# Decoder block: gated convolution, paged stick-breaking attention, gated feed-forward network

A Trainium2 kernel in Tile, and a series of changes to it. Each change is traced through the code, then its result is given.

The first phase accumulates the input projections on the TensorEngine from high and low float32r halves made by `split`, while VectorE, ScalarE and GpSimd run a 31-tap convolution and the generator `conv_norm`. The second phase runs two interleaved streams of 48 attention steps plus paged sample attention inside `tc.manual_schedule`, with queries in the `Q` buffers, scores in PSUM and cache pages in six `kv` slots. The third phase projects nine token tiles with the eight `w_out` tiles in `WO`, normalizes them, and runs the feed-forward products over operands stored in `X`. Pools give each tag a fixed number of slots, and once these are all taken a later tile of the tag gets a slot only after all accesses of an earlier one have ended. Dependencies between engines are derived from the access history of each buffer.

## The inputs

The reference program's inputs, by name, type and shape:

~~~text
x_prompt: float32 [1, 1024, 1024]
x_sample: float32 [8, 8, 1024]
cache_k: float32 [1, 160, 128, 8, 64]
cache_v: float32 [1, 160, 128, 8, 64]
state_conv: float32 [1, 8, 30, 512]
state_ffn: float32 [1, 8, 2, 2816]
page_table: int32 [8, 16]
c_prompt: float32 [1, 1024]
c_sample: float32 [8, 1024]
w_ada: float32 [1, 1024, 6144]
b_ada: float32 [1, 6144]
w_in: float32 [1, 1024, 2560]
sb_bias: float32 [1, 8]
w_dw: float32 [1, 31, 512]
b_dw: float32 [1, 512]
cln_g: float32 [1, 512]
cln_b: float32 [1, 512]
gn_sb: float32 [1, 512]
gn_conv: float32 [1, 512]
w_out: float32 [1, 1024, 1024]
ln1_g: float32 [1, 1024]
ln1_b: float32 [1, 1024]
w_up: float32 [1, 1024, 5632]
w_fdw: float32 [1, 3, 2816]
b_fdw: float32 [1, 2816]
w_down: float32 [1, 2816, 1024]
ln2_g: float32 [1, 1024]
ln2_b: float32 [1, 1024]
~~~

## The kernel

This version passes the check below. Parts that the changes do not touch are left out, as marked.

~~~python
from contextlib import ExitStack
import numpy as np
import concourse.bass as bass
import concourse.tile as tile
from concourse import mybir
F32 = mybir.dt.float32
F32R = mybir.dt.float32r
BF = mybir.dt.bfloat16
I32 = mybir.dt.int32
AF = mybir.ActivationFunctionType
OP = mybir.AluOpType
PSUM = bass.MemoryType.PSUM
DRAM = bass.MemoryType.DRAM
D = 1024
TP = 1024
TS = 64
T = TP + TS
KT = 8
NFF = 22
ALPHA = 2.0 ** 0.25
EPS = 1e-5
CH = ((0, 384), (384, 768), (768, T))
CHA = ((0, 378), (378, 756), (756, T))
NPG = 16
QC = 256
BK = 126
NEG = -1e30
NB = 272
NW = 12
KVB = 6
NPT = (0, 10, 10, 10)
ADAN = 2
NCV = 9
NPV = 5
NORMN = 2
SOFF = 2
MERGE = tuple(range(2, 30, 3))
PREP = 2
ENG = (mybir.EngineType.PE, mybir.EngineType.Activation, mybir.EngineType.DVE)
GROUPS = ((0, 8), (8, 15), (15, NFF))
CST = {}
# ... lines 42 to 46 left out
NCST = _at
VEC = {}
# ... lines 49 to 54 left out
NVEC = _at
# ... lines 56 to 58 left out
    def put(n, a):
        c[:a.shape[0], CST[n][0]:CST[n][1]] = a
# ... lines 61 to 76 left out
def body(nc, tc, d):
    V, A, G, PE, SY = nc.vector, nc.scalar, nc.gpsimd, nc.tensor, nc.sync
    class Open:
        def __init__(self, **kw):
            kw.setdefault("bufs", 1)
            kw.setdefault("reuse_waits", "tile")
            self.cm = tc.tile_pool(**kw)
            self.p = self.cm.__enter__()
        def tile(self, shape, dt, name, bufs=None, tag=None):
            return self.p.tile(shape, dt, name=name, tag=tag or name, **({"bufs": bufs} if bufs else {}))
        def close(self):
            self.cm.__exit__(None, None, None)
# ... lines 89 to 98 left out
    def raw(shape, dt=F32):
        return rawp.tile(shape, dt, "raw", bufs=3)
    vec = per.tile([128, NVEC], F32, "vec")
    SY.dma_start(vec, d["vec"])
    def vc(n, i=0, j=None, k=1):
        a = VEC[n][0] + i
        return vec[:, a:a + (k if j is None else j - i)]
    cst = csp.tile([128, NCST], F32, "cst")
    cs = csp.tile([128, KT, 32], F32, "cs")
    cin = csp.tile([128, KT, 9], F32, "cin")
    SY.dma_start(cin, d["cT"])
    def ck(n):
        return cst[:, CST[n][0]:CST[n][1]]
    epsc = per.tile([128, 1], F32, "epsc")
# ... lines 113 to 116 left out
    mod = per.tile([128, 4, KT, 9], F32, "mod")
    ident = per.tile([128, 128], F32, "ident")
    qscr = drp.tile([4, 128, T], F32, "qscr")
    vscr = drp.tile([4, 127, 9, 128], F32, "vscr")
    gscr = drp.tile([9, 2, D], F32, "gscr")
    cscr = drp.tile([128, 4, T], F32, "cscr")
    fscr = drp.tile([128, 4, NFF, 256], F32, "fscr")
    fsscr = drp.tile([128, NFF, TS], F32, "fsscr")
    xscr = drp.tile([T, D], F32, "xscr")
    psA = Open(name="psA", space=PSUM)
    HH = hpool.tile([128, KT, T], F32R, "HH")
    HL = hpool.tile([128, KT, T], F32R, "HL")
    catt = catp.tile([128, 4, T], F32, "catt")
    ring = [0]
    XB = 4
    xdma = []
    def ada_unit(st, j):
        P = psA.tile([128, 512], F32, "pa", bufs=1)
# ... lines 135 to 147 left out
        ps = stp.tile([128, 256], F32, "ps", bufs=2)
        V.tensor_copy(ps, P[:, 0:256])
        if st < 2:
            Q = psA.tile([128, 2, 16], F32, "pb", bufs=1)
# ... lines 152 to 159 left out
        else:
            Q = psA.tile([128, 256], F32, "pb", bufs=1)
            PE.matmul(Q[0:9, :], vc("s9", 0, 9), ps, start=True, stop=True)
            br = stp.tile([9, 2, 128], F32, "br", bufs=2)
            SY.dma_start(br, d["bg"][:, 128 * j:128 * j + 128].unsqueeze(0).to_broadcast([9, 2, 128]))
            V.scalar_tensor_tensor(br, Q[0:9, :].rearrange("p (v c) -> p v c", v=2), 1.0, br, op0=OP.add, op1=OP.add)
            G.dma_start(gscr[:, :, 128 * j:128 * j + 128], br)
    def split(x, hi, lo):
        A.activation(hi, x, AF.Copy)
        V.tensor_sub(lo, x, hi)
    def make_h(j):
        x = stp.tile([128, T], F32, "xT", bufs=XB)
        xdma.append(SY.dma_start(x, d["xT"][:, j, :]).ins)
        V.tensor_scalar(x[:, 0:TP], x[:, 0:TP], mod[:, 1, j, 0:1], mod[:, 0, j, 0:1], op0=OP.mult, op1=OP.add)
        xs = x[:, TP:T].rearrange("p (b t) -> p b t", t=8)
        V.tensor_tensor(xs, xs, mod[:, 1, j, 1:9].unsqueeze(2).to_broadcast([128, 8, 8]), op=OP.mult)
        V.tensor_tensor(xs, xs, mod[:, 0, j, 1:9].unsqueeze(2).to_broadcast([128, 8, 8]), op=OP.add)
        split(x, HH[:, j, :], HL[:, j, :])
    def wsplit(src, pool, bufs, after=None):
        r = raw([128, 1024])
        with ExitStack() as es:
            if after is not None:
                es.enter_context(tc.issue_after(after))
            SY.dma_start(r, src)
        h = pool.tile([128, 1024], F32R, "whi", bufs=bufs)
        l = pool.tile([128, 1024], F32R, "wlo", bufs=bufs)
        split(r, h, l)
        return h, l
    def split_pair(src, pool, name, bufs, r=None):
        if r is None:
            r = raw([128, D])
        SY.dma_start(r, src)
        w = pool.tile([128, 2, D], F32R, name, bufs=bufs)
        split(r, w[:, 0], w[:, 1])
        return w
    def mm_kt(ps, w, kt, XH, XL, CH, chunks=(0, 1, 2)):
        h, l = w
        for wt, xt, first, last in ((h, XH, True, False), (h, XL, False, False), (l, XH, False, True)):
            for c in chunks:
                a, b = CH[c]
                PE.matmul(ps[:, c, 0:b - a], wt[:, 128 * kt:128 * kt + 128], xt[:, kt, a:b],
                          start=first and kt == 0, stop=last and kt == KT - 1)
    def win_load(m):
        return wsplit(d["w_in"][m], wsp, 2, xdma[-1] if len(xdma) == KT else None)
    def pso():
        return psA.tile([128, 3, 512], F32, "po", bufs=2)
    cv = cvp.tile([128, 4, T], F32, "cv")
    ups, uss, ubuf = [], [], []
    UW = 30 + TP + 8 * 38
    def glu(c, pg, pa):
        sg = stp.tile([128, T], F32, "st", bufs=3)
        if c % 2 == 0:
            ubuf.append(upp.tile([128, 2, UW], F32, "u", bufs=2))
# ... lines 213 to 219 left out
        for i, (a, b) in enumerate(CHA):
            e = min(b, TP)
            V.tensor_mul(up[:, 30 + a:30 + e], pa[:, i, 0:e - a], sg[:, a:e])
        a = CHA[2][0]
        V.tensor_mul(us[:, :, 30:38], pa[:, 2, TP - a:T - a].rearrange("p (b t) -> p b t", t=8),
                     sg[:, TP:T].rearrange("p (b t) -> p b t", t=8))
        ups.append(up)
        uss.append(us)
        G.dma_start(d["conv_p"][:, c, :], up[:, TP:TP + 30])
        G.dma_start(d["conv_s"][:, c], us[:, :, 8:38])
    convq, poolq = [], []
    def conv(c):
        for k in range(31):
            (poolq if k < NPT[c] else convq).append((c, k))
    def conv_some(n, m):
        for _ in range(min(m, len(poolq))):
            c, k = poolq.pop(0)
            w, op, src = vc("w_dw", c * 31 + k), cv[:, c, 0:TP], ups[c][:, k:k + TP]
            if k == 0:
                A.activation(op, src, AF.Identity, bias=vc("b_dw", c), scale=w)
            else:
                t = stp.tile([128, T], F32, "q", bufs=XB, tag="xT")
                A.activation(t[:, 0:TP], src, AF.Copy, scale=w)
                G.tensor_tensor(op, op, t[:, 0:TP], op=OP.add)
        for _ in range(min(n, len(convq))):
            c, k = convq[0]
            if any(q[0] == c for q in poolq):
                break
            convq.pop(0)
            os = cv[:, c, TP:T].rearrange("p (b t) -> p b t", t=8)
            if k == 0 or k == NPT[c]:
                V.tensor_scalar(os, uss[c][:, :, 0:8], vc("w_dw", c * 31), vc("b_dw", c), op0=OP.mult, op1=OP.add)
                for i in range(1, NPT[c]):
                    V.scalar_tensor_tensor(os, uss[c][:, :, i:i + 8], vc("w_dw", c * 31 + i), os, op0=OP.mult, op1=OP.add)
            w, op, src = vc("w_dw", c * 31 + k), cv[:, c, 0:TP], ups[c][:, k:k + TP]
            if k == 0:
                V.tensor_scalar(op, src, w, vc("b_dw", c), op0=OP.mult, op1=OP.add)
            else:
                V.scalar_tensor_tensor(op, src, w, op, op0=OP.mult, op1=OP.add)
                V.scalar_tensor_tensor(os, uss[c][:, :, k:k + 8], w, os, op0=OP.mult, op1=OP.add)
    def proj_out(ps, dst, scale):
        st = stp.tile([128, T], F32, "st", bufs=3)
        for i, (a, b) in enumerate(CHA):
            A.activation(st[:, a:b], ps[:, i, 0:b - a], AF.Copy, scale=scale)
        G.dma_start(dst, st)
        return st
    def v_natural(p, st):
        vb = stp.tile([128, 9, 128], F32, "vb", bufs=1)
# ... lines 268 to 270 left out
        vn = stp.tile([128, 9, 128], F32, "vnA", bufs=1)
        for g0 in range(0, 9, 4):
            t = psA.tile([128, 4, 128], F32, "pb", bufs=1)
            n = min(4, 9 - g0)
            rk = 127 if n == 4 else 17
            for i in range(n):
                PE.transpose(t[0:rk, i, :], vb[:, g0 + i, 0:rk], ident)
            A.activation(vn[0:rk, g0:g0 + n, :], t[0:rk, 0:n, :], AF.Copy)
        G.dma_start(vscr[p, 0:127, 0:8], vn[0:127, 0:8])
        G.dma_start(vscr[p, 0:17, 8], vn[0:17, 8])
    def tmp():
        return stp.tile([128, T], F32, "q", bufs=XB, tag="xT")
    def mean(parts, n):
        m = psA.tile([128, 512], F32, "m", bufs=1, tag="pa")
        PE.matmul(m[:, 0:n], ck("o512"), parts[:, 0:n], start=True, stop=True)
        return m
    def square_mean(a, b):
        n = b - a
        q = tmp()
        A.activation(q[:, 0:n], cv[:, 0, a:b], AF.Square)
        for c in range(1, 4):
            q2 = tmp()
            A.activation(q2[:, 0:n], cv[:, c, a:b], AF.Square)
            G.tensor_tensor(q[:, 0:n], q[:, 0:n], q2[:, 0:n], op=OP.add)
        r = tmp()
        lnexp(r[:, 0:n], mean(q, n)[:, 0:n])
        return r
    def conv_norm():
        for (a, b) in CHA:
            n = b - a
            q = tmp()
            G.tensor_tensor(q[:, 0:n], cv[:, 0, a:b], cv[:, 1, a:b], op=OP.add)
            for c in range(2, 4):
                G.tensor_tensor(q[:, 0:n], q[:, 0:n], cv[:, c, a:b], op=OP.add)
            m = mean(q, n)
            for c in range(4):
                V.tensor_sub(cv[:, c, a:b], cv[:, c, a:b], m[:, 0:n])
            yield
            r = square_mean(a, b)
            for c in range(4):
                V.tensor_mul(cv[:, c, a:b], cv[:, c, a:b], r[:, 0:n])
            yield
        sil = []
        for c in range(4):
            sil.append(A.activation(cv[:, c, :], cv[:, c, :], AF.Silu, bias=vc("cln_b", c), scale=vc("cln_g", c)))
        with tc.issue_after(sil[-1].ins):
            pre[0] = A.preload_act_table_set(NLE).ins
        yield
        for (a, b) in CHA:
            n = b - a
            r = square_mean(a, b)
            for c in range(4):
                V.scalar_tensor_tensor(cv[:, c, a:b], cv[:, c, a:b], vc("gn_conv", c), r[:, 0:n],
                                       op0=OP.mult, op1=OP.mult)
            G.dma_start(cscr[:, :, a:b], cv[:, :, a:b])
            yield
    w0, w1 = None, None
    p0, p1 = pso(), pso()
    for j in range(KT):
        ada_unit_first = ada_unit(0, j) if j else None
# ... lines 331 to 334 left out
        make_h(j)
        mm_kt(p0, w0, j, HH, HL, CHA)
        mm_kt(p1, w1, j, HH, HL, CHA)
    with tc.issue_after(xdma[-1]):
        SY.dma_start(cst, d["cst"])
    V.tensor_copy(ident, ck("ident"))
    identb = csp.tile([128, 128], BF, "identb")
    V.tensor_copy(identb, ck("ident"))
    maskb = csp.tile([128, 128], BF, "maskb")
    V.tensor_copy(maskb, ck("maskq"))
    bcol = csp.tile([128, 8], F32, "bcol")
    bhi = csp.tile([128, 8], F32R, "bhi")
    blo = csp.tile([128, 8], F32, "blo")
    V.tensor_copy(bhi, vc("sbk", 0, 8))
    V.tensor_sub(blo, vc("sbk", 0, 8), bhi)
    V.tensor_scalar(bcol, bhi, ck("rowhi"), None, op0=OP.mult)
    V.scalar_tensor_tensor(bcol, blo, ck("rowlo"), bcol, op0=OP.mult, op1=OP.add)
    onesr = csp.tile([128, QC], F32, "onesr")
    V.memset(onesr, 1.0)
    glu(0, p0, p1)
    conv(0)
    adaq = [(1, j) for j in range(KT)] + [(2, j) for j in range(KT)]
    def mtile(m):
        w = win_load(m)
        p = pso()
        for kt in range(KT):
            mm_kt(p, w, kt, HH, HL, CHA)
        for _ in range(ADAN):
            if adaq:
                ada_unit(*adaq.pop(0))
        if convq or len(ups) < 4:
            conv_some(NCV, NPV)
        else:
            with tc.high_priority():
                for _ in range(NORMN):
                    next(norm, None)
        return p
    for c in range(1, 4):
        pg = mtile(16 + c)
# ... lines 374 to 376 left out
    NLE = "natural_log_exp_and_others"
    pre = [tc.keep_in_program_order(A.preload_act_table_set(NLE)).ins]
    def act(out, in_, f, **kw):
        with tc.issue_after(pre[0]):
            A.activation(out, in_, f, **kw)
    def lnexp(out, in_):
        act(out, in_, AF.Ln, bias=epsc)
        act(out, out, AF.Exp, scale=-0.5)
    def key_tiles(pool, name, bufs, tag):
        r = []
        for n in ("S", "H"):
            t = pool.tile([128, 2 * UW if pool is upp else 18 * 128], F32R, f"K{n}{name}", bufs=bufs, tag=tag or f"K{n}{name}")
            r.append(t[:, 0:18 * 128].rearrange("p (e b k) -> p e b k", e=2, b=9))
        KS, KH = r
        for t in (KS, KH):
            V.tensor_copy(t[:, :, :, 0], zc[:, 0:18].rearrange("p (a b) -> p a b", a=2))
        for e in range(2):
            O = slice(64 * (1 - e), 64 * (1 - e) + 64)
            A.activation(KH[O, e], ck("colmask")[O].unsqueeze(1).to_broadcast([64, 9, 128]), AF.Copy)
        return KS, KH
    def prep_keys(KS, KH, kf):
        for e in range(2):
            R = slice(64 * e, 64 * e + 64)
            O = slice(64 * (1 - e), 64 * (1 - e) + 64)
# ... lines 401 to 410 left out
    def prep0():
        keys[0] = key_tiles(upp, "0", 2, "u")
        kf, qf = catt[:, 2, 0:TP], catt[:, 3, 0:TP]
        SY.dma_start(kf, d["kT"][0, :, 0:TP])
        SY.dma_start(qf, qscr[0, :, 0:TP])
        for _ in prep_keys(*keys[0], kf):
            pass
        pairs[0] = [qf, None, *keys[0]]
    zc = per.tile([128, 24], F32, "zc")
    V.memset(zc, 0.0)
    norm = conv_norm()
    for p in range(4):
# ... lines 423 to 425 left out
        if p == PREP:
            prep0()
    while adaq:
        ada_unit(*adaq.pop(0))
    conv_some(len(convq), len(poolq))
    for _ in norm:
        pass
    for p in (psA, stp, hpool, wsp, cvp):
        p.close()
    psB = Open(name="psB", space=PSUM)
    kvp = Open(name="kvp")
    smp = Open(name="smp")
    bp = Open(name="bp")
    scr = psB.tile([128, 2, 512], F32, "scr")
    avt = psB.tile([128, 2, 2, 128], F32, "av")
    accs = psB.tile([128, 2, QC], F32, "acc")
    av, avT = avt[:, 0], avt[:, 1]
    Q0 = [[r[:, i] for i in range(2)] for r in (raw([128, 2, 2, QC], F32R) for x in range(2))]
    Q = [[[bp.tile([128, 2, QC], F32R, f"Q{n}{x}{i}") for n in "SL"] for i in range(2)] for x in range(2)]
    tots = bp.tile([128, 2, QC], F32, "tot")
    def values(p):
        vn = bp.tile([127, 9, 128], F32, "vn", bufs=2)
        SY.dma_start(vn[:, 0:8], vscr[p, :, 0:8])
        SY.dma_start(vn[0:17, 8], vscr[p, 0:17, 8])
        return vn
    pairs[0][1] = values(0)
    keys[1] = key_tiles(bp, "1", 1, None)
    def prep_pair(p):
        kf, qf = raw([128, TP]), raw([128, TP])
        SY.dma_start(kf, d["kT"][p, :, 0:TP])
        SY.dma_start(qf, qscr[p, :, 0:TP])
        pairs[p] = [qf, values(p), *keys[p % 2]]
        yield from prep_keys(*keys[p % 2], kf)
    class Step:
        pass
    chunks = [[(p, c) for p in range(4) for c in cs_] for cs_ in ((3, 0), (2, 1))]
    steps = [[], []]
    for x in range(2):
        for j, (p, qc) in enumerate(chunks[x]):
            top = (QC * qc + QC - 1) // BK
            for b in range(top, -1, -1):
                t = Step()
                t.x, t.p, t.qc, t.b, t.j, t.first, t.last = x, p, qc, b, j, b == top, b == 0
                t.q0, t.k0 = QC * qc, BK * b
                t.c0, t.c1 = max(0, t.k0 - t.q0), min(t.k0 + BK - t.q0, QC)
                t.rk = 127 if b < 8 else 17
                t.tot = tots[32 * (2 * (j % 2) + x):32 * (2 * (j % 2) + x) + 1, :, t.c0:]
                steps[x].append(t)
    NS = len(steps[0])
    def q_prep(x, j):
        p, qc = chunks[x][j]
        qf = pairs[p][0]
        qs, ql = Q[x][j % 2] if j else Q0[x]
        q0, q1 = QC * qc, QC * qc + QC
        for e in range(2):
            R = slice(64 * e, 64 * e + 64)
            O = slice(64 * (1 - e), 64 * (1 - e) + 64)
            V.tensor_copy(qs[R, e], qf[R, q0:q1])
            V.tensor_copy(qs[O, e], qs[R, e])
            if j:
                G.tensor_tensor(ql[R, e], qf[R, q0:q1], qs[R, e], op=OP.subtract)
                G.tensor_scalar(ql[O, e], onesr[O], bcol[O, 2 * p + e:2 * p + e + 1], None, op0=OP.mult)
            else:
                V.tensor_sub(ql[R, e], qf[R, q0:q1], qs[R, e])
                A.activation(ql[O, e], onesr[O], AF.Copy, scale=bcol[O, 2 * p + e:2 * p + e + 1])
        G.memset(tots[32 * (2 * (j % 2) + x):32 * (2 * (j % 2) + x) + 1], 0.0)
    def qk(t):
        _, _, KS, KH = pairs[t.p]
        qs, ql = Q[t.x][t.j % 2] if t.j else Q0[t.x]
        rk, c0, c1, b = t.rk, t.c0, t.c1, t.b
        t.zt = psB.tile([128, 2, QC], F32, "z", bufs=4)
        for e in range(2):
            z = t.zt[0:rk, e, c0:]
            PE.matmul(z, KS[:, e, b, 0:rk], qs[:, e, c0:], start=e == 0, stop=False, skip_group_check=True)
            if c1 > c0:
                m0 = t.q0 + c0 - t.k0
                PE.matmul(t.zt[0:rk, e, c0:c1], identb[:, 0:rk], maskb[:, m0:m0 + c1 - c0],
                          start=False, stop=False, skip_group_check=True)
            PE.matmul(z, KH[:, e, b, 0:rk], ql[:, e, c0:], start=False, stop=False, skip_group_check=True)
        t.z = t.zt[0:rk, :, c0:]
    def soft_a(t):
        t.lt = bp.tile([128, 2, QC], F32, "l", bufs=6)
        t.l = t.lt[0:t.rk, :, t.c0:]
        act(t.l, t.z, AF.Abs)
        act(t.l, t.l, AF.Exp, scale=-1.0)
    def soft_b(t):
        act(t.l, t.l, AF.Ln, bias=1.0)
    def soft_c(t):
        V.scalar_tensor_tensor(t.l, t.z, 0.0, t.l, op0=OP.max, op1=OP.add)
    def carry_in(t):
        V.tensor_copy(t.lt[0:1, :, t.c0:], t.tot)
    def tri(t):
        PE.matmul(t.z, ck("negtri")[0:t.rk, 0:t.rk], t.l, start=False, stop=True, skip_group_check=True)
    def weigh(t):
        act(t.l, t.z, AF.Exp)
    def carry_out(t):
        if t.b:
            V.tensor_copy(t.tot, t.zt[0:1, :, t.c0:])
    outs, rmsq = {}, []
    def accumulate(t):
# ... lines 526 to 529 left out
        if t.last:
            g = t.p, t.qc // 2
            ready = g in outs
            if not ready:
                outs[g] = bp.tile([128, 2, QC], F32, "o", bufs=2)
            V.tensor_copy(outs[g][:, t.qc % 2], acc)
            V.memset(acc, 0.0)
            if ready:
                rmsq.append(g)
    def rms_a(src, n):
        sq = bp.tile([128, 512], F32, "sq", bufs=1)
        act(sq[:, 0:n], src, AF.Square)
        return sq[:, 0:n]
    def rms_b(sq, ms):
        PE.matmul(ms, ck("blk64"), sq, start=True, stop=True)
        lnexp(sq, ms)
    def flat(g):
        return outs[g].rearrange("p a b -> p (a b)")
    def rms_gain(g, r):
        p, h = g
        V.scalar_tensor_tensor(catt[:, p, 512 * h:512 * h + 512], flat(g), vc("gn_sb", p), r, op0=OP.mult, op1=OP.mult)
    ptab = bp.tile([1, 128], I32, "ptab")
    SY.dma_start(ptab, d["ptab"])
    npool = d["kv"].shape[0]
    sq_ = smp.tile([128, 3, 4, TS], F32, "sqkv")
    SY.dma_start(sq_[:, 0], qscr[:, :, TP:T].rearrange("m p t -> p m t"))
    SY.dma_start(sq_[:, 1], d["kT"][:, :, TP:T].rearrange("m p t -> p m t"))
    SY.dma_start(sq_[:, 2], d["vT"][:, :, TP:T].rearrange("m p t -> p m t"))
    qbd = smp.tile([128, 8, 4, 32], F32, "qbd")
    vnew = smp.tile([64, 512], F32, "vnew")
    osT = bp.tile([128, 4, TS], F32, "osT")
    anew = smp.tile([64, 512], F32, "anew")
    spn = smp.tile([64, 512], F32, "spn")
    sn = smp.tile([128, 4, TS], F32, "sn")
    zn = smp.tile([64, 512], F32, "zn")
    tm = smp.tile([64, 512], F32, "tmn")
    G.memset(qbd, 0.0)
    def softplus(dst, src, tmp):
        act(tmp, src, AF.Abs)
        act(tmp, tmp, AF.Exp, scale=-1.0)
        act(tmp, tmp, AF.Ln, bias=1.0)
        V.scalar_tensor_tensor(dst, src, 0.0, tmp, op0=OP.max, op1=OP.add)
    def block_queries():
        for e in range(2):
            R = slice(64 * e, 64 * e + 64)
            for hp in range(4):
                for s in range(2):
                    src = sq_[R, 0, hp, :].rearrange("p (q s t) -> p q s t", s=2, t=8)[:, :, s, :]
                    dst = qbd[R].rearrange("p (q s) h c -> p q s h c", s=2)[:, :, s, hp,
                                                                           16 * s + 8 * e:16 * s + 8 * e + 8]
                    V.tensor_copy(dst, src)
    def new_block():
        t = scr[:, 1]
        for hp in range(4):
            PE.transpose(t[0:64, 128 * hp:128 * hp + 128], sq_[:, 2, hp, :], ck("ident"))
        act(vnew, t[0:64, :], AF.Copy)
        t = scr[:, 0, 0:256].rearrange("p (s t) -> p s t", s=4)
        for sp in range(4):
            for s in range(2):
                for hp in range(4):
                    PE.matmul(t[32 * hp:32 * hp + 32, sp, :], qbd[:, 2 * sp + s, hp, :], sq_[:, 1, hp, :],
                              start=s == 0, stop=s == 1, skip_group_check=True)
        act(sn, t, AF.Identity, bias=vc("sbs"))
        yield
        t = scr[:, 1]
        for sp in range(4):
            PE.transpose(t[0:64, 128 * sp:128 * sp + 128], sn[:, sp, :], ck("ident"))
        V.tensor_add(zn, t[0:64, :], ck("masks")[0:64])
        softplus(spn, zn, tm)
        yield
        t = scr[:, 0]
        PE.matmul(t[0:64, :], ck("ntri")[0:64, 0:64], spn, start=True, stop=True)
        V.tensor_add(zn, zn, t[0:64, :])
        act(anew, zn, AF.Exp)
        yield
    page_dma = []
    def load_pages(seq, u):
        t = kvp.tile([128, 2, 1024], F32, "kv", bufs=KVB)
        for j in range(2):
            i = seq * NPG + 2 * u + j
            with ExitStack() as st:
                if len(page_dma) >= 4:
                    st.enter_context(tc.issue_after(page_dma[-4].ins))
                pg = SY.value_load(ptab[0:1, i:i + 1], min_val=0, max_val=npool - 1)
            page_dma.append(SY.dma_start(t[:, j, :], d["kv"][bass.ds(pg, 1)].rearrange("o p c -> (o p) c")))
        return t
    NU = NPG // 2
    sst = [Step() for _ in range(4 * NU)]
    WO, wq = [], []
    def wo_load():
        if len(wq) < KVB:
            r = raw([128, D])
            SY.dma_start(r, d["w_out"][len(wq)])
            wq.append(r)
    def wo_split():
        if len(WO) < len(wq):
            w = kvp.tile([128, 2, D], F32R, "wo", bufs=KVB, tag="kv")
            split(wq[len(WO)], w[:, 0], w[:, 1])
            WO.append(w)
    def pages(s):
        if s >= len(sst) - 1:
            wo_load()
        if s > len(sst):
            wo_load()
            wo_load()
        if s < len(sst):
            sst[s].kv = [load_pages(2 * (s // NU) + i, NU - 1 - s % NU) for i in range(2)]
    def s_scores(s):
        t, sp = scr[:, s % 2, 0:256], s // NU
        for i in range(2):
            for hp in range(4):
                PE.matmul(t[32 * hp:32 * hp + 32, :], qbd[:, 2 * sp + i, hp, :],
                          sst[s].kv[i][:, :, 128 * hp:128 * hp + 128], start=i == 0, stop=i == 1)
        sst[s].sc = smp.tile([128, 256], F32, "ssc", bufs=2)
    def s_bias(s):
        act(sst[s].sc, scr[:, s % 2, 0:256], AF.Identity, bias=vc("sbs"))
    def s_turn(s):
        for j in range(2):
            PE.matmul(scr[:, s % 2, 256 + 128 * j:384 + 128 * j], sst[s].sc[:, 128 * j:128 * j + 128], ck("ident"),
                      start=j == 0, stop=False, skip_group_check=True)
    def s_soft(s):
        sp, z = s // NU, scr[:, s % 2, 256:512]
        tmp = smp.tile([128, 256], F32, "stm", bufs=2)
        sst[s].sp = smp.tile([128, 256], F32, "spt", bufs=2)
        softplus(sst[s].sp, z, tmp)
        la = sst[s].la = smp.tile([128, 256], F32, "lac", bufs=2)
        if s % NU == 0:
            G.memset(la[64:128, 128:256], 0.0)
            V.tensor_copy(la[0:64, 128:256], spn[:, 128 * sp:128 * sp + 128])
        else:
            G.tensor_tensor(la[:, 128:256], sst[s - 1].la[:, 0:128], sst[s - 1].sp[:, 0:128], op=OP.add)
        V.tensor_add(la[:, 0:128], la[:, 128:256], sst[s].sp[:, 128:256])
    def s_tri(s):
        z = scr[:, s % 2, 256:512]
        PE.matmul(z, ck("ntri"), sst[s].sp, start=False, stop=False, skip_group_check=True)
        PE.matmul(z, ck("nones"), sst[s].la, start=False, stop=True, skip_group_check=True)
    def s_weigh(s):
        sst[s].ar = smp.tile([128, 256], F32, "sar", bufs=2)
        act(sst[s].ar, scr[:, s % 2, 256:512], AF.Exp)
    def s_values(s):
        sp = s // NU
# ... lines 671 to 675 left out
        for j in range(2):
            for i in range(2):
                for hp in range(4):
                    PE.matmul(av[32 * hp:32 * hp + 32, i, :], sst[s].ar[:, 128 * j + 32 * hp:128 * j + 32 * hp + 32],
                              sst[s].kv[i][:, j, 512 + 128 * hp:512 + 128 * hp + 128],
                              start=False, stop=s % NU == NU - 1 and j == 1, skip_group_check=True)
        if s % NU == NU - 1:
            sst[s].ob = smp.tile([128, 2, 128], F32, "ob", bufs=1)
            V.tensor_copy(sst[s].ob, av)
    def s_out(s):
        sp = s // NU
        for i in range(2):
            PE.transpose(avT[:, i, :], sst[s].ob[:, i, :], ck("ident"))
        for i in range(2):
            for e in range(2):
                R = slice(64 * e, 64 * e + 64)
                src = avT[R, i, :].rearrange("p (h s e t) -> p h s e t", h=4, s=2, e=2)[:, :, i, e, :]
                V.tensor_copy(osT[R, :, 8 * (2 * sp + i):8 * (2 * sp + i) + 8], src)
    last = len(sst) - 1
    slots = [[("new", 0)], [("new", 1)], [("new", 2)], [("scores", 0)], [("scores", 1)], [("turn", 0)]]
    for s in range(last + 1):
        slots.append(([("out", s - 1)] if s and s % NU == 0 else []) + [("tri", s), ("turn", s + 1)])
        if s in MERGE:
            slots.append([("values", s), ("scores", s + 2)])
        else:
            slots.append([("values", s)])
            slots.append([("scores", s + 2)])
    slots.append([("out", last)])
    slots = [[]] * SOFF + [[(n, s) for n, s in w if s <= last or n == "new"] for w in slots]
    q_prep(0, 0)
    q_prep(1, 0)
    V.memset(accs, 0.0)
    block_queries()
    newb = new_block()
    for s in range(3):
        pages(s)
    def after(h, i):
        for n, s in slots[h] if h < len(slots) else []:
            if i == 0 and n == "tri":
                s_weigh(s)
            if i == 1 and n == "scores":
                s_bias(s)
            if i == 1 and n == "turn":
                s_soft(s)
    def sample(h):
        for n, s in slots[h] if h < len(slots) else []:
            if n == "new":
                next(newb)
# ... lines 724 to 735 left out
    with tc.manual_schedule(engines=set(ENG)):
# ... lines 737 to 747 left out
        for h in range(max(2 * NS, len(slots))):
            x, k = h % 2, h // 2
            kinds = [n for n, _ in (slots[h] if h < len(slots) else [])]
            if h >= 2 * NS:
                sample(h)
                after(h, 0)
# ... lines 754 to 756 left out
            ky = k + 1 if x == 0 else k + 2
            y = steps[1 - x][ky] if ky < NS else None
            tri(t)
            if y:
# ... lines 761 to 769 left out
            if y:
                soft_b(y)
            if k + 1 < NS:
                carry_in(steps[x][k + 1])
            if y:
                soft_c(y)
            accumulate(t)
            if k + 2 < NS:
                u = steps[x][k + 2]
                qk(u)
                if u.last and k + 3 < NS:
                    q_prep(x, u.j + 1)
            after(h, 1)
            if rmsq and rms is None:
                g = rmsq.pop(0)
                rms = [g, rms_a(flat(g), 512)]
            if x == 0 and k % 12 == 2 and t.p < 3:
                prep = prep_pair(t.p + 1)
            next(prep, None)
            if h > 2 * NS - KVB:
                wo_split()
        while len(WO) < KVB:
            wo_load()
            wo_split()
        while rms or rmsq:
            if rms is None:
                g = rmsq.pop(0)
                rms = [g, rms_a(flat(g), 512)]
            rms_b(rms[1], scr[:, 0])
            rms_gain(*rms)
# ... lines 800 to 802 left out
        for p in range(4):
            V.scalar_tensor_tensor(catt[:, p, TP:T], osT[:, p, :], vc("gn_sb", p), sq[:, 64 * p:64 * p + 64],
                                   op0=OP.mult, op1=OP.mult)
    for p in (psB, bp, smp, upp, csp):
# ... lines 807 to 814 left out
    def bank():
        return psC.tile([128, 512], F32, "pu", bufs=8)
    while len(WO) < KT:
        WO.append(split_pair(d["w_out"][len(WO)], wop, "wo", KT - KVB))
    X = [[[h2x.tile([128, 7, NB], F32R, f"X{kt}{s}") for s in range(2)] for kt in range(4)]]
    g1p = arn.tile([128, D], F32, "g1p")
    g1s = vtp.tile([128, 4 * NB], F32, "g1s", tag="vt")
# ... lines 822 to 824 left out
    mA = per.tile([128, KT, 9], F32, "mA")
    mB = per.tile([128, KT, 9], F32, "mB")
    V.tensor_tensor(mA, mod[:, 3], vc("ln1_g", 0, 8).unsqueeze(2).to_broadcast([128, KT, 9]), op=OP.mult)
    V.tensor_tensor(mB, mod[:, 3], vc("ln1_b", 0, 8).unsqueeze(2).to_broadcast([128, KT, 9]), op=OP.mult)
    V.tensor_add(mB, mB, mod[:, 2])
    def row_stats(pool, y, n):
        st = pool.tile([128, 2, 6], F32, "bst", bufs=2)
        for c in range(2):
            V.bn_stats(st[0:n, c, :], y[0:n, 512 * c:512 * c + 512])
        mv = pool.tile([128, 2], F32, "bmv", bufs=2)
        V.bn_aggr(mv[0:n], st[0:n])
        w = pool.tile([128, 4], F32, "bw", bufs=2)
        v = w[0:n, 0:1]
        V.tensor_scalar(v, mv[0:n, 1:2], EPS, None, op0=OP.add)
        act(w[0:n, 1:2], v, AF.Ln)
        act(w[0:n, 2:3], w[0:n, 1:2], AF.Exp, scale=-0.5)
        r = w[0:n, 2:3]
        V.tensor_tensor(w[0:n, 1:2], r, r, op=OP.mult)
        V.tensor_tensor(w[0:n, 1:2], w[0:n, 1:2], v, op=OP.mult)
        V.tensor_scalar(w[0:n, 1:2], w[0:n, 1:2], -0.5, 1.5, op0=OP.mult, op1=OP.add)
        V.tensor_tensor(w[0:n, 3:4], w[0:n, 1:2], r, op=OP.mult)
        return mv[0:n, 0:1], w[0:n, 3:4]
    def combine(o):
        def sub(i, j, k):
            G.tensor_tensor(o[:, i], o[:, j], o[:, k], op=OP.subtract)
        sub(2, 7, 0)
        sub(4, 5, 7)
        sub(1, 5, 2)
        sub(6, 3, 1)
    def operands_pair(g, q, ya, yb):
        for kt in range(4):
            pt = bank().rearrange("p (a b) -> p a b", a=4)
            for i, (y, k) in enumerate(((ya, kt), (yb, kt), (ya, kt + 4), (yb, kt + 4))):
                PE.transpose(pt[:, i, :], y[:, 128 * k:128 * k + 128], ident)
            o = cp.tile([128, 8, 128], F32, "ot", bufs=2)
            for k, dst, src in ((kt, o[:, 0:8:7], pt[:, 0:2]), (kt + 4, o[:, 3:6:2], pt[:, 2:4])):
                A.activation(dst, src, AF.Identity, bias=mB[:, k, 0:1], scale=mA[:, k, 0:1])
            combine(o)
            c = slice(128 * q, 128 * q + 128)
            split(o[:, 0:7], X[g][kt][0][:, :, c], X[g][kt][1][:, :, c])
    def operands_sample(y):
# ... lines 866 to 868 left out
        hs = cp.tile([128, KT, 8, 8], F32, "hs", bufs=2, tag="ot")
        V.tensor_tensor(hs, pt.rearrange("p k (b t) -> p k b t", t=8),
                        mA[:, :, 1:9].unsqueeze(3).to_broadcast([128, KT, 8, 8]), op=OP.mult)
        o = cp.tile([128, 8, 4, 32], F32, "os")
# ... lines 873 to 877 left out
    def sample_split(g):
        for kt in range(4):
            split(osm[:, 0:7, kt, 16 * g:16 * g + 16], X[g][kt][0][:, :, 256:NB], X[g][kt][1][:, :, 256:NB])
# ... lines 881 to 885 left out
        def part(i, src):
            split(src, W[i][:, 0], W[i][:, 1])
# ... lines 888 to 900 left out
    for tt in (8, 0, 4, 1, 5, 2, 6, 3, 7):
        t0 = 128 * tt
        n = min(128, T - t0)
        cc = arn.tile([128, 4, 128], F32, "cc")
# ... lines 905 to 907 left out
        ca = arn.tile([128, 2, 4, 128], F32R, "ca")
        cb = arn.tile([128, 2, 4, 128], F32R, "cb")
# ... lines 910 to 918 left out
        if tt == 7:
            wA = catp.tile([128, 4, T], F32R, "wA", tag="catt")
            W = [wA[:, i, 0:1024].rearrange("p (s c) -> p s c", s=2) for i in range(4)]
            W += [arn.tile([128, 2, 512], F32R, "w4", tag="ca"), arn.tile([128, 2, 512], F32R, "w5", tag="cb")]
            s1 = arn.tile([128, 512], F32, "s1", tag="cc")
# ... lines 924 to 926 left out
        y = cp.tile([128, D], F32, "y", bufs=4)
# ... lines 928 to 940 left out
    W.append(arn.tile([128, 2, 512], F32R, "w6", tag="g1p"))
    for _ in weights0:
        pass
    def y_tile(i):
        pool, name, n = (kvp, "kv", KVB) if i < KVB else (wop, "wo", KT - KVB)
        t = pool.tile([128, 2 * D], F32R, "Y", bufs=n, tag=name)
        return t[:, 0:7 * NB].rearrange("p (i c) -> p i c", i=7)
    X.append([[y_tile(2 * kt + s) for s in range(2)] for kt in range(4)])
    def product(acc, i, gs_, start):
        for kt in range(4):
            for wt, xt, p in ((0, 0, 0), (0, 1, 1), (1, 0, 2)):
                for g in gs_:
                    PE.matmul(acc[g][:, 0:NB], W[i][:, wt, 128 * kt:128 * kt + 128], X[g][kt][xt][:, i, :],
                              start=start and kt == 0 and p == 0, stop=kt == 3 and p == 2, skip_group_check=True)
    def up(f, gss):
        if f:
            gp = dp.tile([128, 2 + TP], F32, "gp", bufs=2)
            gs = dp.tile([128, 8, 10], F32, "gs", bufs=2)
            vt = dp.tile([128, 2, 2, NB], F32, "vt", bufs=2)
        else:
            gp = gpp.tile([128, 2 + TP], F32, "gp")
            gs = gpp.tile([128, 8, 10], F32, "gs")
            vt = vtp.tile([128, 4 * NB], F32, "vt").rearrange("p (h g i) -> p h g i", h=2, g=2)
        def gate_out(fn, g, h):
            s = 4 * h + 2 * g
            fn(gp[:, 2 + 128 * s:2 + 128 * s + 256], slice(0, 256), lambda a: a)
            fn(gs[:, s:s + 2, 2:10], slice(256, NB), lambda a: a.rearrange("p (b t) -> p b t", t=8))
        for gg in gss:
            PA, PB, PC = ({g: bank() for g in gg} for _ in range(3))
# ... lines 970 to 995 left out
        c = dp.tile([128, 4, NB], F32, "gc", bufs=2)
# ... lines 997 to 1021 left out
    sft = dp.tile([128, NFF, 8, 2], F32, "sft")
    SY.dma_start(sft, d["sffn"])
    fop = dp.tile([128, NFF, 2], F32, "fop")
    fos = dp.tile([128, NFF, 8, 2], F32, "fos")
# ... lines 1026 to 1040 left out
    acc = [ep.tile([128, D], F32, f"acc{i}") for i in range(9)]
    rows, g2 = [None, None], {}
    def load_rows(i):
        rows[i] = ep.tile([128, 2, D], F32, "rows", bufs=1)
        SY.dma_start(rows[i], d["lnr"][2 * i:2 * i + 2].unsqueeze(0).to_broadcast([128, 2, D]))
        if i == 0:
            A.activation(rows[0], rows[0], AF.Copy, scale=ALPHA)
    def load_gates():
        g2["p"] = ep.tile([128, D], F32, "g2p")
        SY.dma_start(g2["p"], gscr[0:1, 1, :].to_broadcast([128, D]))
        g2["s"] = ep.tile([64, D], F32, "g2s")
        for b in range(8):
            SY.dma_start(g2["s"][8 * b:8 * b + 8], gscr[b + 1:b + 2, 1, :].to_broadcast([8, D]))
    def finish(tt, pd, t0, n, g2):
        w = ep.tile([128, 8], F32, "fw", bufs=3)
        a = acc[tt]
        for c in range(2):
            cs_ = slice(512 * c, 512 * c + 512)
            z = ep.tile([128, 512], F32, "fz", bufs=2)
# ... lines 1060 to 1063 left out
        y = ep.tile([128, D], F32, "fy", bufs=2, tag="fx")
# ... lines 1065 to 1078 left out
    def prefetch(n):
        for f in range(len(ws), min(n, NFF)):
            ws.append(split_pair(d["w_down"][f], wdp, "wd", NW))
    def f_tile(grp, tt):
        f0, f1 = GROUPS[grp]
        nf, n = f1 - f0, min(128, T - 128 * tt)
        fr = wdp.tile([128, 8, 128], F32, "fr", bufs=2)[:, 0:nf, 0:n]
        fx = wdp.tile([128, 2, 8, 128], F32R, "ft", bufs=2)
        SY.dma_start(fr, fscr[:, tt // 2, f0:f1, 128 * (tt % 2):128 * (tt % 2) + n] if tt < 8 else fsscr[:, f0:f1])
        split(fr, fx[:, 0, 0:nf, 0:n], fx[:, 1, 0:nf, 0:n])
        return fx
    for grp, (f0, f1) in enumerate(GROUPS):
        nf = f1 - f0
        for tt in range(9):
# ... lines 1093 to 1096 left out
            pd = psE.tile([128, 2, 512], F32, "pd", bufs=4)
# ... lines 1098 to 1113 left out
            elif grp == 1:
                V.tensor_add(a, a, p)
                x = ep.tile([128, D], F32, "fx", bufs=2)
# ... lines 1117 to 1125 left out
OUTS = {
# ... lines 1127 to 1157 left out
    def put(name, arr):
        v[:, VEC[name][0]:VEC[name][1]] = arr
# ... lines 1160 to 1173 left out
def kernel(**inputs):
# ... lines 1175 to 1178 left out
    d = {k: nc.dram_tensor(k, x.shape, mybir.dt.from_np(x.dtype), kind="ExternalInput").ap()
         for k, x in arrays.items()}
    for k, s in OUTS.items():
        d[k] = nc.dram_tensor(k, s, F32, kind="ExternalOutput").ap()
# ... lines 1183 to 1199 left out
~~~

## The check

Each version is built for the chip and then run in the instruction-level simulator with its race detector on. The run must end, and the outputs must be finite and agree with the reference within bounds. A version can fail by a data race (a PSUM bank conflict among them), a semaphore race, a deadlock, NaN or inf, wrong values, a read of memory that it has not written, or a refusal by the build. The simulator fills memory that was never written with NaN and refuses most reads of bytes that still belong to an earlier tile. Tile gives a tile its slot at its first write; tiles of one tag take their slots in the order in which the code first writes them, while other ready work may be reordered; a deadlock over slots is found when the kernel is built.

## Change 1, to the kernel above

~~~diff
--- before.py
+++ after.py
@@ -615,23 +615,7 @@
         return t
     NU = NPG // 2
     sst = [Step() for _ in range(4 * NU)]
-    WO, wq = [], []
-    def wo_load():
-        if len(wq) < KVB:
-            r = raw([128, D])
-            SY.dma_start(r, d["w_out"][len(wq)])
-            wq.append(r)
-    def wo_split():
-        if len(WO) < len(wq):
-            w = kvp.tile([128, 2, D], F32R, "wo", bufs=KVB, tag="kv")
-            split(wq[len(WO)], w[:, 0], w[:, 1])
-            WO.append(w)
     def pages(s):
-        if s >= len(sst) - 1:
-            wo_load()
-        if s > len(sst):
-            wo_load()
-            wo_load()
         if s < len(sst):
             sst[s].kv = [load_pages(2 * (s // NU) + i, NU - 1 - s % NU) for i in range(2)]
     def s_scores(s):
@@ -702,6 +686,7 @@
             slots.append([("scores", s + 2)])
     slots.append([("out", last)])
     slots = [[]] * SOFF + [[(n, s) for n, s in w if s <= last or n == "new"] for w in slots]
+    WO = []
     q_prep(0, 0)
     q_prep(1, 0)
     V.memset(accs, 0.0)
@@ -786,11 +771,6 @@
             if x == 0 and k % 12 == 2 and t.p < 3:
                 prep = prep_pair(t.p + 1)
             next(prep, None)
-            if h > 2 * NS - KVB:
-                wo_split()
-        while len(WO) < KVB:
-            wo_load()
-            wo_split()
         while rms or rmsq:
             if rms is None:
                 g = rmsq.pop(0)
~~~

The change removes `wo_load` and `wo_split`, so no `w_out` tile is loaded or split during attention, and the later `while len(WO) < KT` loop starts from an empty `WO`. Two things are to be checked: whether the `wo` slots in `wop`, `KT - KVB` of them, suffice for all tiles `WO` keeps live, and whether the `kv` slots of `kvp` pass from page tiles to `y_tile` only after their last read.

`KT = 8` and `KVB = 6`, so `split_pair(d["w_out"][len(WO)], wop, "wo", KT - KVB)` works with two slots. `WO` is empty at `while len(WO) < KT`, so eight tiles are requested. Apart from the read of the high half inside `split`, no line of that loop reads one. They stay listed for the token loop `for tt in (8, 0, 4, 1, 5, 2, 6, 3, 7)`, whose operands `ca` and `cb` carry 4 + 4 slices of 128, one per weight tile.

`WO[0]` and `WO[1]` take both slots. The `split` into `WO[2]` waits for one of them, which is free only after the ninth turn. The first turn cannot finish without `WO[2]`, so its `ca` and `cb` stay held and the second turn cannot write its own. The sources of `WO[2]`, `WO[3]` and `WO[4]` fill the three `raw` slots, so the load for `WO[5]` waits too. The circle is closed.

Page tiles and the first six `Y` tiles are both 8192 bytes per partition in six `kv` slots. `s_scores` and `s_values` read the pages, and `y_tile` comes after the token loop, so that handover adds no fault.

Verdict: it deadlocks.

Result: the version deadlocked.

~~~text
DeadlockException: Deadlock detected!
Tile wo_7684 (needed by I-7685, InstActivation from kernel.py::168) is waiting for a slot of tag 'wo' (without tag= or offset=, a tile's tag is its name) of pool 'wop' (bufs=2); all of that tag's slots are held by wo_7674, wo_7679.
Tile raw_7697 (needed by I-7698, InstDMACopy from kernel.py::191) is waiting for a slot of tag 'raw' (without tag= or offset=, a tile's tag is its name) of pool 'rawp' (bufs=3); all of that tag's slots are held by raw_7682, raw_7687, raw_7692.
Tile ca_7847 (needed by I-7849, InstActivation from kernel.py::168) is waiting for a slot of tag 'ca' (without tag= or offset=, a tile's tag is its name) of pool 'arn' (bufs=1); all of that tag's slots are held by ca_7740.
[cut]
~~~

## Change 2, to the kernel above

~~~diff
--- before.py
+++ after.py
@@ -475,23 +475,19 @@
     def q_prep(x, j):
         p, qc = chunks[x][j]
         qf = pairs[p][0]
-        qs, ql = Q[x][j % 2] if j else Q0[x]
+        qs, ql = Q[x][j % 2]
         q0, q1 = QC * qc, QC * qc + QC
         for e in range(2):
             R = slice(64 * e, 64 * e + 64)
             O = slice(64 * (1 - e), 64 * (1 - e) + 64)
             V.tensor_copy(qs[R, e], qf[R, q0:q1])
             V.tensor_copy(qs[O, e], qs[R, e])
-            if j:
-                G.tensor_tensor(ql[R, e], qf[R, q0:q1], qs[R, e], op=OP.subtract)
-                G.tensor_scalar(ql[O, e], onesr[O], bcol[O, 2 * p + e:2 * p + e + 1], None, op0=OP.mult)
-            else:
-                V.tensor_sub(ql[R, e], qf[R, q0:q1], qs[R, e])
-                A.activation(ql[O, e], onesr[O], AF.Copy, scale=bcol[O, 2 * p + e:2 * p + e + 1])
+            G.tensor_tensor(ql[R, e], qf[R, q0:q1], qs[R, e], op=OP.subtract)
+            G.tensor_scalar(ql[O, e], onesr[O], bcol[O, 2 * p + e:2 * p + e + 1], None, op0=OP.mult)
         G.memset(tots[32 * (2 * (j % 2) + x):32 * (2 * (j % 2) + x) + 1], 0.0)
     def qk(t):
         _, _, KS, KH = pairs[t.p]
-        qs, ql = Q[t.x][t.j % 2] if t.j else Q0[t.x]
+        qs, ql = Q[t.x][t.j % 2]
         rk, c0, c1, b = t.rk, t.c0, t.c1, t.b
         t.zt = psB.tile([128, 2, QC], F32, "z", bufs=4)
         for e in range(2):
~~~

The change makes the first chunk of each stream use `Q[x][0]` and the GpSimd path in `q_prep`, where it used `Q0` with VectorE and ScalarE. Two things are to be checked: whether every `qk` read of `Q[x][0]` for chunk 0 precedes its rewrite by `q_prep` for chunk 2, and whether the `Q0` tiles, still requested from `raw` but never written, leave its slots available.

With `QC = 256` and `BK = 126`, chunks 0 and 1 have 9 and 3 blocks in stream 0, and 7 and 5 in stream 1, so chunk 2 begins at step 12 in both. Its `q_prep(x, u.j + 1)` stands after `qk(u)` for step 11, at `k` = 9. The last `qk` of chunk 0 is step 8 or step 6, issued at `k` = 6 or 4. The rewrite of `Q[x][0]` thus follows those reads in the code, and the tracked write-after-read dependence makes VectorE and GpSimd wait for the matmuls. Step 12 is read at `k` = 10, after the rewrite.

`q_prep` and `qk` both select `Q[...][j % 2]`, and `R` with `O` covers all 128 partitions for each `e`, so `qk` reads nothing unwritten. The GpSimd operands are all in SBUF; the Trainium skill, in "GPSIMD Engine Reference", bars that engine from PSUM.

The two `raw` calls behind `Q0` are never followed by a write. A slot is given at the first write, so they take none, and all three `raw` slots serve `prep_pair` and `wo_load`.

Verdict: it passes the check.

Result: the version passed the check.

## Change 3, to the kernel above

~~~diff
--- before.py
+++ after.py
@@ -286,29 +286,32 @@
         return m
     def square_mean(a, b):
         n = b - a
-        q = tmp()
-        A.activation(q[:, 0:n], cv[:, 0, a:b], AF.Square)
-        for c in range(1, 4):
-            q2 = tmp()
-            A.activation(q2[:, 0:n], cv[:, c, a:b], AF.Square)
-            G.tensor_tensor(q[:, 0:n], q[:, 0:n], q2[:, 0:n], op=OP.add)
-        r = tmp()
-        lnexp(r[:, 0:n], mean(q, n)[:, 0:n])
-        return r
+        w = [tmp() for _ in range(2)]
+        q = [w[c // 2][:, 512 * (c % 2):512 * (c % 2) + n] for c in range(4)]
+        for c in range(4):
+            A.activation(q[c], cv[:, c, a:b], AF.Square)
+        G.tensor_tensor(q[0], q[0], q[1], op=OP.add)
+        V.tensor_add(q[2], q[2], q[3])
+        V.tensor_add(q[0], q[0], q[2])
+        lnexp(q[1], mean(q[0], n)[:, 0:n])
+        return q[1]
     def conv_norm():
-        for (a, b) in CHA:
+        def center(a, b):
             n = b - a
-            q = tmp()
-            G.tensor_tensor(q[:, 0:n], cv[:, 0, a:b], cv[:, 1, a:b], op=OP.add)
-            for c in range(2, 4):
-                G.tensor_tensor(q[:, 0:n], q[:, 0:n], cv[:, c, a:b], op=OP.add)
-            m = mean(q, n)
+            w = tmp()
+            q = [w[:, 0:n], w[:, 512:512 + n]]
+            G.tensor_tensor(q[0], cv[:, 0, a:b], cv[:, 1, a:b], op=OP.add)
+            V.tensor_add(q[1], cv[:, 2, a:b], cv[:, 3, a:b])
+            V.tensor_add(q[0], q[0], q[1])
+            m = mean(q[0], n)
             for c in range(4):
                 V.tensor_sub(cv[:, c, a:b], cv[:, c, a:b], m[:, 0:n])
-            yield
+        def scale(a, b):
             r = square_mean(a, b)
             for c in range(4):
-                V.tensor_mul(cv[:, c, a:b], cv[:, c, a:b], r[:, 0:n])
+                V.tensor_mul(cv[:, c, a:b], cv[:, c, a:b], r)
+        for f, i in ((center, 0), (center, 1), (scale, 0), (center, 2), (scale, 1), (scale, 2)):
+            f(*CHA[i])
             yield
         sil = []
         for c in range(4):
@@ -317,11 +320,9 @@
             pre[0] = A.preload_act_table_set(NLE).ins
         yield
         for (a, b) in CHA:
-            n = b - a
             r = square_mean(a, b)
             for c in range(4):
-                V.scalar_tensor_tensor(cv[:, c, a:b], cv[:, c, a:b], vc("gn_conv", c), r[:, 0:n],
-                                       op0=OP.mult, op1=OP.mult)
+                V.scalar_tensor_tensor(cv[:, c, a:b], cv[:, c, a:b], vc("gn_conv", c), r, op0=OP.mult, op1=OP.mult)
             G.dma_start(cscr[:, :, a:b], cv[:, :, a:b])
             yield
     w0, w1 = None, None
~~~

The change packs the partial sums of `square_mean` and `conv_norm` into halves of `tmp` tiles, shares the adds between GpSimd and VectorE, and interleaves centering with scaling across `CHA`. Two things are to be checked: whether each range of `cv` is fully centered before `square_mean` reads it, and whether the `XB` slots of tag `xT` suffice while the returned `q[1]` keeps its tile live.

The tuple of calls runs `center` 0, `center` 1, `scale` 0, `center` 2, `scale` 1, `scale` 2. For each index the four `V.tensor_sub` writes to `cv[:, c, a:b]` stand before the `square_mean` that reads those columns, and the three ranges of `CHA` are disjoint, so the tracked dependences keep each range centered first. `Silu` reads whole rows after all six calls.

The ranges are 378, 378 and 332 wide. A second half starts at column 512 and ends by 890, inside `T` = 1088, so the halves do not overlap. A mean also fits one PSUM bank, 512 fp32 by the Trainium skill's "PSUM — Partial Sum Buffer". `lnexp` first overwrites `q[1]` from a mean of `q[0]`, which already includes the GpSimd add that read `q[1]`.

`square_mean` writes two `xT` tiles and `center` one, against `XB = 4`. `w[1]` ends with `V.tensor_add(q[0], q[0], q[2])`. `w[0]` lasts through the four readers of `r`, which need no later `xT` tile. Every wait for a slot therefore ends on earlier work.

Verdict: it passes the check.

Result: the version passed the check.
